# A change to a kernel

A Trainium2 kernel in raw Bass. Each change is traced through the code before it is run; then its result is given, and at the end why.

## The inputs

From the reference program:

~~~python
D_MODEL = 1024
BATCH = 1
SEQ = 1024
DEPTH = 1
DEC_BATCH = 8
DEC_SEQ = 16
PAST_LEN = 512
CHUNK = 64
MIX_W = D_MODEL // 2
N_BRANCH = 4
CONV_W = 4
EPS = 1e-6
S5_GROUP = 16
S5_GROUPS = MIX_W // S5_GROUP
S5_STATE = 64
GDN_HEADS = 4
GDN_DK = MIX_W // GDN_HEADS
GDN_DV = MIX_W // GDN_HEADS
LRU_BLOCKS = 8
LRU_BW = MIX_W // LRU_BLOCKS
LRU_C = 8.0
SSD_HEADS = 8
SSD_HEADDIM = MIX_W // SSD_HEADS
SSD_GROUPS = 2
SSD_STATE = 128
SSD_CONV_DIM = MIX_W + 2 * SSD_GROUPS * SSD_STATE
N_EXPERTS = 16
N_EXPERT_GROUPS = 4
EXPERTS_PER_GROUP = N_EXPERTS // N_EXPERT_GROUPS
TOP_K = 2
D_EXPERT = D_MODEL // 2
MOE_BLOCK = 128
IN_SPLITS = (MIX_W, 3 * MIX_W, MIX_W, GDN_HEADS, GDN_HEADS, MIX_W, MIX_W, MIX_W, SSD_CONV_DIM, SSD_HEADS, N_BRANCH * D_MODEL)
IN_COLS = sum(IN_SPLITS)
kernel_name = 'hybrid_streaming_encoder_step'
~~~

The reference program's inputs, by name, type and shape:

~~~text
x_prompt: float32 [1, 1024, 1024]
x_sample: float32 [8, 16, 1024]
c_prompt: float32 [1, 1024]
c_sample: float32 [8, 1024]
state_s5_re: float32 [1, 8, 32, 64]
state_s5_im: float32 [1, 8, 32, 64]
state_gdn: float32 [1, 8, 4, 128, 128]
cache_gdn_conv: float32 [1, 8, 3, 1536]
state_lru: float32 [1, 8, 512]
cache_lru_conv: float32 [1, 8, 3, 512]
state_ssd: float32 [1, 8, 8, 64, 128]
cache_ssd_conv: float32 [1, 8, 3, 1024]
norm_mix_w: float32 [1, 1024]
norm_moe_w: float32 [1, 1024]
norm_final_w: float32 [1024]
w_ada: float32 [1, 1024, 6144]
b_ada: float32 [1, 6144]
w_in: float32 [1, 1024, 9232]
s5_a_re: float32 [1, 32, 64]
s5_a_im: float32 [1, 32, 64]
s5_b_re: float32 [1, 32, 64, 16]
s5_b_im: float32 [1, 32, 64, 16]
s5_c_re: float32 [1, 32, 16, 64]
s5_c_im: float32 [1, 32, 16, 64]
s5_log_dt: float32 [1, 32]
s5_d: float32 [1, 512]
s5_w_glu: float32 [1, 512, 512]
gdn_conv_w: float32 [1, 4, 1536]
gdn_a_log: float32 [1, 4]
gdn_dt_bias: float32 [1, 4]
gdn_norm_w: float32 [1, 128]
lru_conv_w: float32 [1, 4, 512]
lru_conv_b: float32 [1, 512]
lru_w_a: float32 [1, 8, 64, 64]
lru_b_a: float32 [1, 512]
lru_w_x: float32 [1, 8, 64, 64]
lru_b_x: float32 [1, 512]
lru_lambda: float32 [1, 512]
ssd_conv_w: float32 [1, 4, 1024]
ssd_conv_b: float32 [1, 1024]
ssd_a_log: float32 [1, 8]
ssd_dt_bias: float32 [1, 8]
ssd_d: float32 [1, 8]
ssd_norm_w: float32 [1, 512]
w_branch: float32 [1, 4, 512, 1024]
w_out: float32 [1, 1024, 1024]
router_w: float32 [1024, 16]
router_bias: float32 [16]
moe_w_gate: float32 [1, 16, 1024, 512]
moe_w_up: float32 [1, 16, 1024, 512]
moe_w_down: float32 [1, 16, 512, 1024]
~~~

## The kernel

This version passes the check below. Parts that the changes do not touch are left out, as marked.

~~~python
from contextlib import ExitStack
import numpy as np
import concourse.bass as bass
from concourse import mybir
F32 = mybir.dt.float32
ALU = mybir.AluOpType
ACT = mybir.ActivationFunctionType
AX = mybir.AxisListType
P = 128
D = 1024
KD = D // P
NP_TOK, NSEQ, SLEN = 1024, 8, 16
T = NP_TOK + NSEQ * SLEN
N3 = T // 3
NT = T // P
MIX = D // 2
KM = MIX // P
GH, SH = 4, 8
NE = 16
BLK = 128
NB = -(-(2 * T + NE * (BLK - 1)) // BLK)
EPS = 1e-6
Q5 = 8
NQ = T // Q5
# ... lines 25 to 28 left out
ROUND = 12582912.0
# ... lines 30 to 45 left out
def plan_tiles():
# ... lines 47 to 61 left out
    names += [x for m in range(4) for x in (("lru_r", m, 0), ("lru_i", m, 1))]
    names += merge(2)
# ... lines 64 to 71 stand in the diff
        at[(name, m)] = (s, count[s])
        count[s] += 1
    return at
FILL = plan_tiles()
def plan_loads():
# ... lines 77 to 88 left out
    add(("ua", 0), ("s5_bc", 0), ("glu", 0))
    merge(0)
# ... lines 91 to 96 stand in the diff
def slot_count(a, g):
    n = 0
# ... lines 99 to 111 left out
def build(nc, A):
    with ExitStack() as ctx:
        def sb(name, shape):
            return ctx.enter_context(nc.sbuf_tensor(name, shape, F32))
        def sem(name):
            return ctx.enter_context(nc.semaphore(name))
# ... lines 118 to 123 left out
        hist = sb("hist", [P, 24 * 24])
# ... lines 125 to 133 left out
        ARENA = 46080
        arena = sb("arena", [P, ARENA])
        psum = ctx.enter_context(nc.psum_tensor("psum", [P, 8 * 512], F32))
        def cut(start, n):
            assert start + n <= ARENA
            return arena[:, start:start + n]
        W = [cut(0, 4096), cut(4096, 4096)]
        AW = [cut(at, 4096) for at in (0, 4096, 8192, 12288, 17408, 31232)]
        HT = cut(8192, KD * T).rearrange("p (k t) -> p k t", k=KD)
        Y = cut(17408, KM * T).rearrange("p (k t) -> p k t", k=KM)
        R0 = 22016
        MRG0 = 36864
        merged = cut(MRG0, KD * T).rearrange("p (k t) -> p k t", k=KD)
        X = cut(R0, KD * T).rearrange("p (k t) -> p k t", k=KD)
        def bank(b, n=512, w=1):
            return psum[:, 512 * b:512 * b + n]
        def pset(s):
            return psum[:, 1536 * s:1536 * (s + 1)].rearrange("p (b c) -> p b c", b=3)[:, :, 0:N3]
        def tri3(ap):
            return ap.rearrange("p (b c) -> p b c", b=3)
        def c_(name, a=0, n=None):
            o, w = CST[name]
            return cst[:, o + a:o + a + (w if n is None else n)]
        def v_(name, a=0, n=1):
            return vec[:, VEC[name][0] + a:VEC[name][0] + a + n]
        ident, ones = c_("ident"), c_("ones")
        mod3 = mod[:, :].rearrange("p (m s) -> p m s", s=9)
# ... lines 161 to 167 stand in the diff
        s_dve = sem("s_dve"); s_act = sem("s_act")
        s_phase = sem("s_phase")
        s_aw = [sem("s_aw%d" % i) for i in range(6)]
        s_cond = sem("s_cond"); s_ada = sem("s_ada"); s_mod = sem("s_mod")
        s_sq = sem("s_sq"); s_sq_used = sem("s_sq_used"); s_root = sem("s_root"); s_h = sem("s_h"); s_recip = sem("s_recip")
        s_cb = sem("s_cb"); s_conv = sem("s_conv")
        r_z = sem("r_z"); r_l = sem("r_l"); r_sg = sem("r_sg")
        s_sig = sem("s_sig"); s_acc = sem("s_acc")
        s_out = sem("s_out"); s_pstate = sem("s_pstate")
        c_bc = sem("c_bc"); c_cols = sem("c_cols"); c_diff = sem("c_diff"); c_exp = sem("c_exp")
        c_gram = sem("c_gram"); c_tok = sem("c_tok"); c_ops = sem("c_ops"); c_lk = sem("c_lk"); c_p = sem("c_p")
        c_ps = sem("c_ps"); c_d = sem("c_d"); c_x = sem("c_x"); c_w = sem("c_w"); c_nw = sem("c_nw"); c_u = sem("c_u")
        c_us = sem("c_us"); c_o = sem("c_o"); c_os = sem("c_os"); c_ut = sem("c_ut"); c_um = sem("c_um")
        c_s = sem("c_s"); c_ss = sem("c_ss")
        d_bc = sem("d_bc"); d_diff = sem("d_diff"); d_exp = sem("d_exp"); d_ops = sem("d_ops"); d_y = sem("d_y")
        d_ys = sem("d_ys"); d_bm = sem("d_bm"); d_s = sem("d_s"); d_ss = sem("d_ss"); d_gated = sem("d_gated")
        l_sp = sem("l_sp"); l_col = sem("l_col"); l_a = sem("l_a"); l_m = sem("l_m"); l_b = sem("l_b"); l_done = sem("l_done")
        a_mag = sem("a_mag"); a_th = sem("a_th"); a_sin = sem("a_sin"); a_u = sem("a_u"); a_wb = sem("a_wb")
        a_wt = sem("a_wt"); a_wc = sem("a_wc"); a_uc = sem("a_uc"); a_v = sem("a_v"); a_ve = sem("a_ve")
# ... lines 187 to 195 stand in the diff
        e_st = [sem("e_st%d" % i) for i in range(2)]
        f_y = [sem("f_y%d" % i) for i in range(2)]; f_f = sem("f_f"); f_t = sem("f_t"); f_x = sem("f_x")
        class Steps:
            def __init__(self, eng, own):
# ... lines 200 to 203 left out
            def then(self, ins, s=None):
                s = self.own if s is None else s
                self.tell(ins, s)
                self.eng.wait_ge(s, self.n[s.name])
        def end_phase(eng, n):
            eng.drain().then_inc(s_phase, 1)
            eng.wait_ge(s_phase, 3 * (n + 1))
        def wait_fill(eng, name, m):
            s, k = FILL[(name, m)]
            eng.wait_ge(s_fill[s], k + 1)
            return s
        def freed(eng, name, m):
            s, k = FILL[(name, m)]
            eng.wait_ge(s_free[s], k + 1)
        def wait_load(eng, a, g):
            s = SLOT[(a, g)]
            eng.wait_ge(s_w[s], 16 * slot_count(a, g))
            return W[s]
        block = ctx.enter_context(nc.Block())
# ... lines 223 to 263 left out
        assert Rs + CAW + T + 1024 + NQ + 2 * P <= MRG0
        sB4 = rows[:, 0:1024].rearrange("p (w q r c) -> p w q r c", w=2, q=4, c=32)
        sLAST = [small[:, 256 + 36 * w:292 + 36 * w].rearrange("p (q b) -> p q b", b=9) for w in range(4)]
        st = [cut(Rl + i * T, T) for i in range(4)]
# ... lines 268 to 274 stand in the diff
        btab = cut(G0 + 144 * 8, NB * NB)
        cmpA, cmpB = cut(31232, 576), cut(31232 + 576, 576)
        ones_row, mask_row, cum_row = cut(E0, T), cut(E0 + 2 * T, T), cut(E0 + 3 * T, T)
        htok = [cut(17408, D), cut(18432, D)]
        INT = mybir.dt.int32
        w12 = hist[:, 0:18].rearrange("p (k c) -> p k c", k=2)
        posf, posi = hist[:, 20:38], hist[:, 40:58].bitcast(INT)
        idxi = hist[:, 60:60 + NB].bitcast(INT)
        ecol = hist[0:16, 100:110]
# ... lines 284 to 290 stand in the diff
        xT = [cut(14336, D), cut(15360, D)]
        esg, ehid, ehT = cut(16384, 512), cut(16896, 512), cut(17408, 512)
        yb = [cut(17920, D), cut(18944, D)]
        yg = [[cut(12288 + 1024 * (2 * i + k), D) for k in range(2)] for i in range(2)]
        ff = [cut(16384, D), cut(17408, D)]
# ... lines 296 to 302 stand in the diff
        colK, colW, colL = small[:, 116:124], small[:, 124:132], small[:, 132:196]
        nexpa = small[0:16, 200:201]
        S5N = ["dt", "mag", "th", "sin", "cos", "den", "fre", "fim", "t0", "t1", "lre", "lim", "c1", "s1"]
# ... lines 306 to 310 left out
        def over(ap, n):
            return ap.unsqueeze(2).to_broadcast([ap.shape[0], ap.shape[1], n])
        def by(ap, n):
            return ap.unsqueeze(1).to_broadcast([ap.shape[0], n, ap.shape[1]])
        sq_no, sq_reader, root_no = {}, {}, {}
# ... lines 316 to 322 stand in the diff
                if i < terms - 1:
# ... lines 324 to 329 left out
        def pe_tile(pe, name, m, w, src, K):
            s, k = FILL[(name, m)]
            if k >= 1:
                pe.wait_ge(s_free[s], k)
# ... lines 334 to 338 left out
        def pe_group(pe, name, g, src, K, per):
            w = wait_load(pe, name, g).rearrange("p (m k c) -> p m k c", m=4096 // (K * P), k=K)
            for m in range(per):
                pe_tile(pe, name, per * g + m, w[:, m], src, K)
        def pe_sumsq(pe, name, m, sq):
            s, k = FILL[(name, m)]
            if k >= 1:
                pe.wait_ge(s_free[s], k)
            terms = sq_no[(name, m)]
            for i, q in enumerate(terms):
                pe.wait_ge(s_sq, q + 1)
                for n in range(3):
                    last = nc.tensor.matmul(pset(s)[:, n, :], ones, sq[q % 2][:, n * N3:(n + 1) * N3],
                                            start=(i == 0), stop=(i == len(terms) - 1))
                last.then_inc(s_sq_used if i < len(terms) - 1 else s_fill[s], 1)
        def act_sumsq(act, name, m, sq, srcs):
            for q, src in zip(sq_no[(name, m)], srcs):
                if q >= 2:
                    act.wait_ge(*sq_reader[q - 2])
                nc.scalar.activation(sq[q % 2], src, ACT.Square).then_inc(s_sq, 1)
        def act_root(St, name, m, dst, scale):
            s = wait_fill(St.eng, name, m)
            if root_no[(name, m)] >= 1:
                St.eng.wait_ge(s_recip, root_no[(name, m)])
            nc.scalar.activation(tri3(dst), pset(s), ACT.Sqrt, bias=c_("eps"), scale=scale).then_inc(s_free[s], 1)
        def dve_recip(V, name, m, rs, rt):
            freed(V.eng, name, m)
            V.then(nc.vector.reciprocal(rs, rt), s_recip)
        def dve_norm(V, x, h, aw, sh):
            for k in range(KD):
                V.then(nc.vector.tensor_tensor(h[:, k, :], x[:, k, :], V.rs, ALU.mult))
                nc.vector.tensor_scalar(h[:, k, 0:NP_TOK], h[:, k, 0:NP_TOK], aw[:, k, 0:1], sh[:, k, 0:1],
                                        ALU.mult, ALU.add)
                hs = seqs(h[:, k, :])
                V.then(nc.vector.tensor_tensor(hs, hs, over(aw[:, k, 1:9], SLEN), ALU.mult))
                V.then(nc.vector.tensor_tensor(hs, hs, over(sh[:, k, 1:9], SLEN), ALU.add),
                       s_h if k == KD - 1 else None)
        def cb_seq(c):
            return c[:, 3 + NP_TOK:CW].rearrange("p (b t) -> p b t", t=3 + SLEN)
        def act_conv_in(St, name, m, n, c):
# ... lines 379 to 381 left out
            ps, d = pset(s), c[n % 2]
# ... lines 383 to 393 left out
        def dve_conv(V, n, c, dst, wname, wt, ntile, bias=None):
# ... lines 395 to 413 left out
        MERGES = [1, 3, 2, 0]
# ... lines 415 to 423 left out
        def act_merge(act, k):
            at = MERGES.index(k) * KD
            for m in range(KD):
                s = wait_fill(act, "gate%d" % k, m)
                if at + m >= 2:
                    act.wait_ge(s_acc, at + m - 1)
                nc.scalar.activation(tri3(mg_sig[m % 2]), pset(s), ACT.Sigmoid).then_inc(s_free[s], 1)
        def dve_merge(V, k):
            for m in range(KD):
                freed(V.eng, "gate%d" % k, m)
                s = wait_fill(V.eng, "br%d" % k, m)
                dst = merged[:, m, :] if k == MERGES[0] else mg_tmp
                nc.vector.tensor_tensor(tri3(dst), tri3(mg_sig[m % 2]), pset(s), ALU.mult).then_inc(s_free[s], 1)
                freed(V.eng, "br%d" % k, m)
                if k == MERGES[0]:
                    V.eng.sem_inc(s_acc, 1)
# ... lines 440 to 459 stand in the diff
        def store_block(sp, j):
            sp.wait_ge(e_ya, j + 1)
            sp.wait_ge(e_yd, j + 1)
            sp.dma_start(y_rows[j * BLK:(j + 1) * BLK, :], yb[j % 2]).then_inc(e_st[j % 2], 16)
        @block.sync
        def _(sp):
            for dst, name in ((cst, "cst"), (vec, "vec"), (cond, "cT"), (hist, "hist"), (wrows, "wrows"), (wrouter, "wrouter")):
                sp.dma_start(dst[:, :], A[name]).then_inc(s_const, 16)
            for g, a in enumerate(ADA_SLOT):
                if g == ADA_EARLY:
                    sp.dma_start(X, A["xT"]).then_inc(s_x, 16)
                if a in ADA_SLOT[:g]:
                    sp.wait_ge(s_ada, g - ADA_SLOT[:g][::-1].index(a))
                sp.dma_start(AW[a], A["ada"][g]).then_inc(s_aw[a], 16)
            before = {a: ("ada", g) for g, a in enumerate(ADA_SLOT) if a < 2}
            for a, g, s in LOADS:
                if s in before:
# ... lines 477 to 479 left out
                    elif pa == "gdn_state":
                        sp.wait_ge(c_ss, NC7)
                        sp.dma_start(A["gdn_p"], cS).then_inc(s_pstate, 16)
                        sp.wait_ge(c_ss, NC7 + GH)
                        sp.dma_start(A["gdn_s"], W[s]).then_inc(s_pstate, 16)
                        sp.wait_ge(s_pstate, 32)
                    elif pa == "ssd_state":
                        sp.wait_ge(d_ss, NC7)
                        sp.dma_start(A["ssd_p"], dH).then_inc(s_pstate, 16)
                        sp.wait_ge(d_ss, NC7 + NSEQ)
                        sp.dma_start(A["ssd_s"], W[s]).then_inc(s_pstate, 16)
                        sp.wait_ge(s_pstate, 64)
                    elif pa == "lru_w":
                        sp.wait_ge(s_phase, 3 * 10)
                    elif pa == "s5_bc":
                        sp.wait_ge(s_phase, 3 * 12)
# ... lines 496 to 498 left out
                sp.dma_start(W[s], A[a][g]).then_inc(s_w[s], 16)
# ... lines 500 to 516 stand in the diff
                other = sp.value_load(eint[:, 3, j:j + 1], min_val=0, max_val=WSET)
                if j:
                    sp.wait_ge(e_d, j)
                sp.dma_start(arena[:, bass.ds(other, 12288)], A["moe"][bass.ds(nxt, 1)].rearrange("a p c -> (a p) c"),
                             cond=(new > 0)).then_inc(e_w[j % 2], 16)
                if j:
# ... lines 523 to 529 stand in the diff
            sp.wait_ge(s_out, 16 * 4)
        @block.tensor
        def _(pe):
            pe.wait_ge(s_const, 16 * 6)
# ... lines 534 to 544 left out
            pe.wait_ge(s_h, 1)
            s, k = FILL[("rows", 0)]
            pe.wait_ge(s_free[s], k) if k else None
            wr = wrows[:, :].rearrange("p (k c) -> p k c", k=KD)
# ... lines 549 to 562 left out
            for c in range(NT):
                t0 = c * P
                sample = c == NC7
                ck = lambda m: QKV[:, m, t0:t0 + P]
                hs = [slice(h * P, (h + 1) * P) for h in range(GH)]
# ... lines 568 to 664 left out
            for c in range(NT):
                t0 = c * P
# ... lines 667 to 730 left out
            for i in range(4):
# ... lines 732 to 739 left out
                for w in range(2):
                    for q in range(4):
                        dst = bank(2 + 2 * w + q // 2)[:, NQ * (q % 2):NQ * (q % 2 + 1)]
# ... lines 743 to 750 left out
                for q in range(4):
                    dst = psum[:, 256 * q:256 * (q + 1)]
# ... lines 753 to 759 left out
                for q in range(4):
# ... lines 761 to 763 left out
                    for h in range(2):
                        dst = bank(6 + j % 2)[:, NQ * h:NQ * (h + 1)]
# ... lines 766 to 774 left out
            for m in range(4):
                pe_tile(pe, "glu", m, wg[:, m], U, KM)
# ... lines 777 to 803 stand in the diff
            pe.wait_ge(m_pos, 1)
            for c in range(NT):
# ... lines 806 to 814 stand in the diff
                    pe.wait_ge(e_xc, j)
                for k in range(KD):
                    last = nc.tensor.transpose(bank(2 + k // 4)[:, P * (k % 4):P * (k % 4 + 1)],
                                               xg[j % 2][:, k * P:(k + 1) * P], ident)
                last.then_inc(e_xt, 1)
            turn_block(0)
            for j in range(NB):
# ... lines 822 to 845 left out
                for n in range(2):
                    for k in range(4):
                        last = nc.tensor.matmul(bank(6 + n), ehT[:, k * P:(k + 1) * P],
# ... lines 849 to 855 stand in the diff
                    pe.wait_ge(f_x, c - 1)
                for k in range(KD):
# ... lines 858 to 866 stand in the diff
            act.wait_ge(s_const, 16 * 6)
            S.then(nc.scalar.activation(cond[:, :], cond[:, :], ACT.Silu), s_cond)
            act.wait_ge(s_x, 16)
# ... lines 870 to 889 left out
            for c in range(NT):
# ... lines 891 to 896 left out
                for n in range(2 * LEV0[c], 2 * (LEV0[c] + LEV[c])):
                    f = n % 2
                    act.wait_ge(c_p, n + 1)
                    nc.scalar.activation(cPS[:, 256 * f:256 * (f + 1)], bank(7 * f)[:, 0:256], ACT.Copy).then_inc(c_ps, 1)
                act.wait_ge(c_u, c + (2 if sample else 1))
                nc.scalar.activation(cU, bank(7 if sample else 4), ACT.Copy).then_inc(c_us, 1)
# ... lines 903 to 988 left out
            for i in range(4):
# ... lines 990 to 992 left out
                nc.scalar.activation(wb[:, 1024:2048], psum[:, 2048:3072], ACT.Copy).then_inc(a_wc, 1)
# ... lines 994 to 996 left out
                for w, x0 in ((0, "s5_x0r"), (1, "s5_x0i")):
                    v = sV[w].rearrange("p (b q n) -> p b q n", b=2, q=2)
                    ps = psum[:, 1024 * (w + 1):1024 * (w + 2)].rearrange("p (b c) -> p b c", b=2)[:, :, 0:2 * NQ]
                    ps = ps.rearrange("p b (q n) -> p b q n", q=2)
# ... lines 1001 to 1026 left out
            for m in range(4):
                s = wait_fill(act, "glu", m)
                nc.scalar.activation(tri3(st[m]), pset(s), ACT.Sigmoid).then_inc(s_free[s], 1)
# ... lines 1030 to 1048 stand in the diff
                    act.wait_ge(e_u, j - 1)
                nc.scalar.activation(xT[j % 2], psum[:, 1024:2048], ACT.Copy).then_inc(e_xc, 1)
            act_turned(0)
            for j in range(NB):
# ... lines 1053 to 1059 left out
                if j >= 2:
                    act.wait_ge(e_st[j % 2], 16 * (j // 2))
# ... lines 1062 to 1089 stand in the diff
                for k in range(2):
                    pool.indirect_dma_start(out=yg[c % 2][k], out_offset=None, in_=y_rows,
                                            in_offset=bass.IndirectOffsetOnAxis(
                                                ap=posi[:, NT * k + c:NT * k + c + 1], axis=0)).then_inc(f_y[c % 2], 16)
        @block.vector
        def _(dve):
            V = Steps(dve, s_dve)
            tt, ts, stt = nc.vector.tensor_tensor, nc.vector.tensor_scalar, nc.vector.scalar_tensor_tensor
            dve.wait_ge(s_const, 16 * 6)
# ... lines 1099 to 1105 left out
            dve.wait_ge(s_x, 16)
# ... lines 1107 to 1113 left out
            ts(tri3(rowt[0][0:16]), pset(s)[0:16], v_("dtb")[0:16], None, ALU.add).then_inc(s_free[s], 1)
            freed(dve, "rows", 0)
            dve.sem_inc(r_z, 1)
# ... lines 1117 to 1135 left out
            for c in range(NT):
                t0 = c * P
# ... lines 1138 to 1204 left out
            for c in range(NT):
                t0 = c * P
# ... lines 1207 to 1326 left out
            for n in (1, 2, 4):
# ... lines 1328 to 1330 left out
                tmp = small[:, 256:256 + 16 * n].rearrange("p (j l) -> p j l", l=n)
# ... lines 1332 to 1431 left out
            for m in range(4):
                freed(dve, "glu", m)
                V.then(tt(Y[:, m, :], U[:, m, :], st[m], ALU.mult), a_gs)
# ... lines 1435 to 1450 stand in the diff
                s4 = src.rearrange("p (n j) -> p n j", j=4)
                si, sj = s4.unsqueeze(2).to_broadcast([P, n, 4, 4]), s4.unsqueeze(3).to_broadcast([P, n, 4, 4])
# ... lines 1453 to 1473 left out
            def pick_both(dst, src):
                V.then(tt(rtmp, src, first1, ALU.mult))
                V.then(nc.vector.reduce_sum(dst[:, 0, :], hd(rtmp, 9), axis=AX.X))
                V.then(tt(rsel, src, picked, ALU.mult))
                V.then(tt(rsel, rsel, rtmp, ALU.subtract))
# ... lines 1479 to 1485 stand in the diff
            V.then(ts(ecol[:, 1:2], ecol[:, 0:1], ROUND, None, ALU.subtract), m_nblk)
            dve.wait_ge(m_start, 1)
            V.then(tt(ecol[:, 2:3], bank(7)[0:16, 200:201], ecol[:, 1:2], ALU.add))
            V.then(ts(ecol[:, 3:4], bank(7)[0:16, 200:201], float(BLK), -1.0, ALU.mult, ALU.add))
            V.then(ts(cum_row[0:16], cum_row[0:16], ecol[:, 3:4], None, ALU.add))
            V.then(ts(cmpB[0:16, 0:NB], c_("block")[0:16], ecol[:, 2:3], None, ALU.is_ge), m_pos)
# ... lines 1492 to 1506 stand in the diff
            V.then(nc.vector.tensor_tensor_scan(erow[:, 3, :], erow[:, 4, :], erow[:, 2, :], 0.0, ALU.mult, ALU.add))
            V.then(ts(erow[:, 4, :], erow[:, 3, :], 0.5, -0.25, ALU.mult, ALU.add))
            V.then(ts(erow[:, 4, :], erow[:, 4, :], ROUND, None, ALU.add))
            V.then(ts(erow[:, 4, :], erow[:, 4, :], ROUND, None, ALU.subtract))
# ... lines 1511 to 1521 stand in the diff
                if j:
# ... lines 1523 to 1525 left out
                nc.vector.tensor_copy(ehT, bank(4)).then_inc(e_htc, 1)
                dve.wait_ge(e_d, j + 1)
# ... lines 1528 to 1534 stand in the diff
                if c >= 2:
                    dve.wait_ge(f_t, c - 1)
                V.then(ts(ff[c % 2], yg[c % 2][0], w12[:, 0, c:c + 1], None, ALU.mult))
# ... lines 1538 to 1542 left out
                if c < NT - 1:
                    V.then(tt(hd(ftmp, 8), hd(p8, 8), over(mod3[:, 40:48, 0], P), ALU.mult))
                else:
# ... lines 1546 to 1556 stand in the diff
def _constants():
    c = np.zeros((P, NCST), np.float32)
# ... lines 1559 to 1682 left out
~~~

## The check

Each version is built for the chip and then run in the instruction-level simulator with its race detector on. The run must end, and the outputs must be finite and agree with the reference within bounds. A version can fail by a data race, a semaphore race, a deadlock, NaN or inf, wrong values, a read of memory that it has not written, or a refusal by the build. The simulator fills memory that was never written with NaN and refuses most reads of bytes that still belong to an earlier tile.

## Change 1, to the kernel above

~~~diff
--- before.py
+++ after.py
@@ -64,8 +64,6 @@
     names += [("ua", m, m % 2) for m in range(4)]
     names += [("glu", m, m % 2) for m in range(4)]
     names += merge(0)
-    names += [("out", m, m % 2) for m in range(KD)]
-    names += [("ss_moe", 0, 0)]
     names += [("ss_final", 0, 0)]
     count, at = [0, 0], {}
     for name, m, s in names:
@@ -91,6 +89,7 @@
     add(("out", 0), ("out", 1))
     return loads
 LOADS = plan_loads()
+SLICES = [2, 0, 1]
 ADA_SLOT = [0, 1, 2, 3, 4, 5, 0, 1, 4, 5, 0, 1]
 ADA_EARLY = 4
 SLOT = {(a, g): s for a, g, s in LOADS}
@@ -161,7 +160,9 @@
         amul3 = amul[:, :].rearrange("p (w m s) -> p w m s", w=2, s=9)
         def seqs(ap):
             return ap[:, NP_TOK:T].rearrange("p (b t) -> p b t", t=SLEN)
-        s_const = sem("s_const"); s_x = sem("s_x"); s_xr = sem("s_xr")
+        s_const = sem("s_const"); s_x = sem("s_x"); s_xr = [sem("s_xr%d" % i) for i in range(3)]
+        o_fill = sem("o_fill"); o_free = sem("o_free"); o_x = sem("o_x"); o_sq = sem("o_sq"); o_acc = sem("o_acc")
+        o_ss = sem("o_ss"); o_root = sem("o_root"); o_rs = sem("o_rs"); o_mul = sem("o_mul"); o_h = sem("o_h"); o_lg = sem("o_lg"); o_lgc = sem("o_lgc")
         s_w = [sem("s_w%d" % i) for i in range(2)]
         s_fill = [sem("s_fillA"), sem("s_fillB")]
         s_free = [sem("s_freeA"), sem("s_freeB")]
@@ -187,9 +188,9 @@
         a_ca = sem("a_ca"); a_k = sem("a_k"); a_dd = sem("a_dd"); a_s = sem("a_s"); a_y = sem("a_y")
         a_g = sem("a_g"); a_gs = sem("a_gs"); a_mask = sem("a_mask"); a_fin = sem("a_fin")
         m_r = sem("m_r"); m_sc = sem("m_sc"); m_mask = sem("m_mask"); m_maskt = sem("m_maskt"); m_nblk = sem("m_nblk")
-        m_start = sem("m_start"); m_pos = sem("m_pos"); m_post = sem("m_post"); m_posi = sem("m_posi"); m_tab = sem("m_tab")
-        m_ht = sem("m_ht"); m_htok = sem("m_htok"); m_hst = [sem("m_hst%d" % i) for i in range(2)]; m_zero = sem("m_zero"); m_idz = sem("m_idz")
-        m_scat = sem("m_scat"); m_idl = sem("m_idl"); m_idt = sem("m_idt"); m_idx = sem("m_idx")
+        m_start = sem("m_start"); m_pos = sem("m_pos"); m_post = sem("m_post"); m_tab = sem("m_tab")
+        m_ht = sem("m_ht"); m_htok = sem("m_htok"); m_hst = [sem("m_hst%d" % i) for i in range(2)]; m_iota = sem("m_iota")
+        m_e0 = sem("m_e0"); m_at = sem("m_at"); m_oj = sem("m_oj"); m_or = sem("m_or"); m_idt = sem("m_idt"); m_idx = sem("m_idx")
         e_w = [sem("e_w%d" % i) for i in range(2)]; e_x = [sem("e_x%d" % i) for i in range(2)]
         e_xt = sem("e_xt"); e_xc = sem("e_xc"); e_g = sem("e_g"); e_u = sem("e_u"); e_sg = sem("e_sg"); e_hid = sem("e_hid")
         e_ht = sem("e_ht"); e_htc = sem("e_htc"); e_d = sem("e_d"); e_ya = sem("e_ya"); e_yd = sem("e_yd")
@@ -268,7 +269,12 @@
         E0 = 35328
         sq_e = [cut(E0, T), cut(E0 + T, T)]
         rs_e, rt_e = cut(E0 + 2 * T, T), cut(E0 + 3 * T, T)
-        res_tmp = cut(31232, P)
+        osq = [cut(31232 + N3 * i, N3) for i in range(2)]
+        oacc = [cut(31232 + N3 * (2 + i), N3) for i in range(2)]
+        ors, ort = cut(31232 + N3 * 4, N3), cut(31232 + N3 * 5, N3)
+        olg = cut(31232 + N3 * 6, N3)
+        res_tmp = cut(31232 + N3 * 7, P)
+        assert 31232 + N3 * 7 + P <= MRG0
         G0 = E0 + 4 * T + P
         scores, rsel, rank, picked, weight, first1, rtmp = [cut(G0 + 144 * i, 144) for i in range(7)]
         grp = cut(G0 + 144 * 7, 36 * 4)
@@ -284,7 +290,12 @@
         erow = hist[0:1, 120:120 + 8 * NB].rearrange("p (a j) -> p a j", j=NB)
         eint_at = hist[0:1, 540:540 + NB].bitcast(INT).rearrange("p (a j) -> p a j", j=NB)
         eint = hist[0:1, 400:400 + 4 * NB].bitcast(INT).rearrange("p (a j) -> p a j", j=NB)
-        islot = cut(G0 + 144 * 8 + NB * NB, BLK)
+        efirst = hist[0:1, 575:576].bitcast(INT)
+        lane = cut(G0 + 144 * 8 + NB * NB, BLK)
+        slot_j, slot_r = hist[:, 300:318], hist[:, 320:338]
+        at_j = cut(G0 + 144 * 8 + NB * NB + BLK, 18 * NB).rearrange("p (q j) -> p q j", j=NB)
+        at_r = cut(19456, 18 * BLK).rearrange("p (q r) -> p q r", r=BLK)
+        assert G0 + 144 * 8 + NB * NB + BLK + 18 * NB <= ARENA
         WSET = 31232
         wset = cut(0, 12288)
         xg = [cut(12288, D), cut(13312, D)]
@@ -296,7 +307,6 @@
         ftmp = cut(18432, D)
         h_rows = A["h_rows"]
         y_rows = A["y_rows"]
-        slot_token = A["slot_token"]
         mg_sig = [cut(R0, T), cut(R0 + T, T)]
         mg_tmp = cut(R0 + 2 * T, T)
         colG, colE, colB = small[:, 0:80], small[:, 96:112], small[:, 112:116]
@@ -316,7 +326,7 @@
         n_sq = used = 0
         for name, m, terms in ([("ss_mix", 0, KD)] + [("qkn", m, 1) for m in range(8)] +
                                [("gdn_ss", m, 1) for m in range(4)] + [("ssd_ss", 0, KM)] +
-                               [("ss_moe", 0, KD), ("ss_final", 0, KD)]):
+                               [("ss_final", 0, KD)]):
             root_no[(name, m)] = len(root_no)
             sq_no[(name, m)] = list(range(n_sq, n_sq + terms))
             for i in range(terms):
@@ -440,20 +450,24 @@
                     V.n[s_acc.name] = V.n.get(s_acc.name, 0) + 1
                 else:
                     V.then(nc.vector.tensor_tensor(merged[:, m, :], merged[:, m, :], mg_tmp, ALU.add), s_acc)
-        def dve_residual(V, name, m, gate, tmp):
-            s = wait_fill(V.eng, name, m)
-            ps, x = pset(s), X[:, m, :]
-            g = mod3[:, gate + m, :]
-            xa = x[:, 0:2 * N3].rearrange("p (b t) -> p b t", b=2)
-            nc.vector.scalar_tensor_tensor(out=xa, in0=ps[:, 0:2, :], scalar=g[:, 0:1], in1=xa, op0=ALU.mult, op1=ALU.add)
-            xb = x[:, 2 * N3:NP_TOK]
-            nc.vector.scalar_tensor_tensor(out=xb, in0=ps[:, 2, 0:NP_TOK - 2 * N3], scalar=g[:, 0:1], in1=xb,
-                                           op0=ALU.mult, op1=ALU.add)
-            t = tmp[:, 0:P].rearrange("p (b t) -> p b t", t=SLEN)
-            nc.vector.tensor_tensor(t, ps[:, 2, NP_TOK - 2 * N3:N3].rearrange("p (b t) -> p b t", t=SLEN),
-                                    over(g[:, 1:9], SLEN), ALU.mult).then_inc(s_free[s], 1)
-            freed(V.eng, name, m)
-            V.then(nc.vector.tensor_tensor(seqs(x), seqs(x), t, ALU.add))
+        def dve_residual(V, u, n, m):
+            V.eng.wait_ge(o_fill, u + 1)
+            ps, x = bank(u % 4), X[:, m, n * N3:(n + 1) * N3]
+            g = mod3[:, 16 + m, :]
+            if n < 2:
+                V.then(nc.vector.scalar_tensor_tensor(out=x, in0=ps[:, 0:N3], scalar=g[:, 0:1], in1=x,
+                                                      op0=ALU.mult, op1=ALU.add), o_x)
+                V.eng.sem_inc(o_free, 1)
+                return
+            w = NP_TOK - 2 * N3
+            xs = x[:, w:N3].rearrange("p (b t) -> p b t", t=SLEN)
+            t = res_tmp.rearrange("p (b t) -> p b t", t=SLEN)
+            V.then(nc.vector.tensor_tensor(t, ps[:, w:N3].rearrange("p (b t) -> p b t", t=SLEN),
+                                           over(g[:, 1:9], SLEN), ALU.mult))
+            V.then(nc.vector.scalar_tensor_tensor(out=x[:, 0:w], in0=ps[:, 0:w], scalar=g[:, 0:1], in1=x[:, 0:w],
+                                                  op0=ALU.mult, op1=ALU.add))
+            V.eng.sem_inc(o_free, 1)
+            V.then(nc.vector.tensor_tensor(xs, xs, t, ALU.add), o_x)
         LEV = [7] * 8 + [4]
         LEV0 = [7 * c for c in range(9)]
         NC7 = NT - 1
@@ -500,17 +514,17 @@
                 before[s] = (a, g)
                 if a == "out" and g == 1:
                     sp.wait_ge(s_phase, 3 * 13)
-                    sp.dma_start(X, A["xT"]).then_inc(s_xr, 16)
-            sp.wait_ge(m_zero, 1)
-            sp.dma_start(slot_token.rearrange("(p j) o -> p (j o)", p=P), cmpB[:, 0:NB]).then_inc(m_idz, 16)
+                    for n in SLICES:
+                        sp.dma_start(X[:, :, n * N3:(n + 1) * N3], A["xT"][:, :, n * N3:(n + 1) * N3]).then_inc(s_xr[n], 16)
             for c in range(NT):
-                sp.wait_ge(m_htok, c + 1)
-                sp.dma_start(h_rows[c * P:(c + 1) * P, :], htok[c % 2]).then_inc(m_hst[c % 2], 16)
-            sp.wait_ge(m_scat, 16 * 18)
-            sp.dma_start(islot[0:NB, :], slot_token.rearrange("(j p) o -> j (p o)", p=BLK)).then_inc(m_idl, 16)
-            sp.wait_ge(s_phase, 3 * 15)
-            e0 = sp.value_load(eint[:, 0, 0:1], min_val=0, max_val=NE - 1)
+                t0 = N3 * SLICES[c // 3] + P * (c % 3)
+                sp.wait_ge(m_htok, 2 * c + 2)
+                sp.dma_start(h_rows[t0:t0 + P, :], htok[c % 2]).then_inc(m_hst[c % 2], 16)
+            sp.wait_ge(m_e0, 1)
+            e0 = sp.value_load(efirst, min_val=0, max_val=NE - 1)
+            sp.wait_ge(m_ht, 2 * NT)
             sp.dma_start(wset, A["moe"][bass.ds(e0, 1)].rearrange("a p c -> (a p) c")).then_inc(e_w[1], 16)
+            sp.wait_ge(m_tab, 1)
             for j in range(NB - 1):
                 nxt = sp.value_load(eint[:, 1, j:j + 1], min_val=0, max_val=NE - 1)
                 new = sp.value_load(eint[:, 2, j:j + 1], min_val=0, max_val=1)
@@ -523,7 +537,7 @@
                     store_block(sp, j - 1)
             store_block(sp, NB - 2)
             store_block(sp, NB - 1)
-            sp.wait_ge(s_phase, 3 * 18)
+            sp.wait_ge(s_phase, 3 * 16)
             sp.dma_start(A["yT"], HT).then_inc(s_out, 16)
             for name, t in (("hist_out", hist_out), ("s5_out", s5_out), ("lru_out", lru_out)):
                 sp.dma_start(A[name], t[:, :]).then_inc(s_out, 16)
@@ -777,27 +791,64 @@
             end_phase(pe, 11)
             pe_merge(pe, 0)
             end_phase(pe, 12)
-            pe_group(pe, "out", 0, merged, KD, 4)
-            pe_group(pe, "out", 1, merged, KD, 4)
-            end_phase(pe, 13)
-            pe_sumsq(pe, "ss_moe", 0, sq_e)
-            pe.wait_ge(s_h, 2)
+            wo = [wait_load(pe, "out", g).rearrange("p (m k c) -> p m k c", m=4, k=KD) for g in range(2)]
+            def out_unit(u, n, m):
+                if u >= 4:
+                    pe.wait_ge(o_free, u - 3)
+                for k in range(KD):
+                    last = nc.tensor.matmul(bank(u % 4)[:, 0:N3], wo[m // 4][:, m % 4, k, :], merged[:, k, n * N3:(n + 1) * N3],
+                                            start=(k == 0), stop=(k == KD - 1))
+                last.then_inc(o_fill, 1)
+            def slice_norm(i):
+                pe.wait_ge(o_acc, KD * (i + 1))
+                if i:
+                    pe.wait_ge(o_lgc, i)
+                nc.tensor.matmul(bank(4)[:, 0:N3], ones, oacc[i % 2], start=True, stop=True).then_inc(o_ss, 1)
             wr = wrouter[:, :].rearrange("p (k c) -> p k c", k=KD)
-            for c in range(NT):
+            def slice_logits(i):
+                n = SLICES[i]
+                pe.wait_ge(o_h, KD * (i + 1))
                 for k in range(KD):
-                    last = nc.tensor.matmul(bank(7)[:, 16 * c:16 * c + 16], HT[:, k, c * P:(c + 1) * P], wr[:, k, :],
+                    last = nc.tensor.matmul(bank(4)[0:16, 0:N3], wr[:, k, :], HT[:, k, n * N3:(n + 1) * N3],
                                             start=(k == 0), stop=(k == KD - 1))
-            last.then_inc(m_r, 1)
-            for c in range(NT):
-                if c >= 2:
-                    pe.wait_ge(m_htok, c - 1)
-                for k in range(KD):
-                    last = nc.tensor.transpose(bank(2 * (c % 2) + k // 4)[:, P * (k % 4):P * (k % 4 + 1)],
-                                               HT[:, k, c * P:(c + 1) * P], ident)
+                last.then_inc(o_lg, 1)
+            def slice_scores(i):
+                pe.wait_ge(o_lgc, i + 1)
+                for c in range(3):
+                    o = 16 * (3 * SLICES[i] + c)
+                    last = nc.tensor.transpose(bank(7)[:, o:o + 16], olg[0:16, P * c:P * (c + 1)], ident[0:16, 0:16])
+                last.then_inc(m_r, 1)
+            def half_rows(i, h):
+                u = 6 * i + h
+                t0 = N3 * SLICES[i] + P * (h // 2)
+                if u >= 2:
+                    pe.wait_ge(m_htok, u - 1)
+                for k in range(4):
+                    last = nc.tensor.transpose(bank(5 + u % 2)[:, P * k:P * (k + 1)], HT[:, 4 * (h % 2) + k, t0:t0 + P], ident)
                 last.then_inc(m_ht, 1)
+            for i, n in enumerate(SLICES):
+                for m in range(KD):
+                    out_unit(KD * i + m, n, m)
+                    if i and m == 1:
+                        slice_norm(i - 1)
+                    if i and m == 5:
+                        slice_logits(i - 1)
+                    if i and m == 6:
+                        slice_scores(i - 1)
+                    if i and m == 7:
+                        half_rows(i - 1, 0)
+                    if i == 2 and m < 5:
+                        half_rows(0, m + 1)
+            slice_norm(2)
+            for h in range(1, 6):
+                half_rows(1, h)
+            slice_logits(2)
+            slice_scores(2)
+            for h in range(6):
+                half_rows(2, h)
             pe.wait_ge(m_mask, 1)
             for c in range(NT):
-                last = nc.tensor.transpose(psum[0:16, 2048 + P * c:2048 + P * (c + 1)], picked[:, 16 * c:16 * c + 16], ident)
+                last = nc.tensor.transpose(psum[0:16, P * c:P * (c + 1)], picked[:, 16 * c:16 * c + 16], ident)
             last.then_inc(m_maskt, 1)
             pe.wait_ge(m_nblk, 1)
             nc.tensor.matmul(bank(7)[0:16, 200:201], c_("before")[0:16], ecol[:, 1:2], start=True, stop=True).then_inc(m_start, 1)
@@ -806,9 +857,13 @@
                 nc.tensor.transpose(bank(7)[:, 16 * c:16 * c + 16], cum_row[0:16, c * P:(c + 1) * P], ident[0:16, 0:16])
             nc.tensor.matmul(bank(7)[0:1, 256:256 + NB], ones[0:16, 0:1], cmpB[0:16, 0:NB],
                              start=True, stop=True).then_inc(m_post, 1)
-            pe.wait_ge(m_idl, 16)
-            nc.tensor.transpose(bank(4)[:, 0:NB], islot[0:NB, :], ident[0:NB, 0:NB]).then_inc(m_idt, 1)
-            end_phase(pe, 14)
+            pe.wait_ge(m_oj, 1)
+            for k in range(2):
+                pe.wait_ge(m_or, k + 1)
+                for q in range(NT * k, NT * (k + 1)):
+                    last = nc.tensor.matmul(bank(4)[:, 0:NB], at_r[:, q, :], at_j[:, q, :], start=(q == 0), stop=(q == 2 * NT - 1))
+            last.then_inc(m_idt, 1)
+            pe.wait_ge(m_at, 1)
             def turn_block(j):
                 pe.wait_ge(e_x[j % 2], 16 * (j // 2 + 1))
                 if j:
@@ -849,7 +904,7 @@
                                                 arena[:, bass.ds(at + (8192 + 1024 * k + 512 * n), 512)],
                                                 start=(k == 0), stop=(k == 3))
                 last.then_inc(e_d, 1)
-            end_phase(pe, 15)
+            end_phase(pe, 13)
             for c in range(NT):
                 pe.wait_ge(f_f, c + 1)
                 if c >= 2:
@@ -858,9 +913,9 @@
                     last = nc.tensor.transpose(bank(2 * (c % 2) + k // 4)[:, P * (k % 4):P * (k % 4 + 1)],
                                                ff[c % 2][:, k * P:(k + 1) * P], ident)
                 last.then_inc(f_t, 1)
-            end_phase(pe, 16)
+            end_phase(pe, 14)
             pe_sumsq(pe, "ss_final", 0, sq_e)
-            end_phase(pe, 17)
+            end_phase(pe, 15)
         @block.scalar
         def _(act):
             S = Steps(act, s_act)
@@ -1030,19 +1085,64 @@
             end_phase(act, 11)
             act_merge(act, 0)
             end_phase(act, 12)
-            end_phase(act, 13)
-            act_sumsq(act, "ss_moe", 0, sq_e, [X[:, k, :] for k in range(KD)])
-            act_root(S, "ss_moe", 0, rt_e, 1.0 / D)
-            act.wait_ge(m_r, 1)
-            nc.scalar.activation(scores, bank(7)[:, 0:144], ACT.Sigmoid).then_inc(m_sc, 1)
-            for c in range(NT):
-                act.wait_ge(m_ht, c + 1)
+            def act_squares(i):
+                for m in range(KD):
+                    q = KD * i + m
+                    act.wait_ge(o_x, q + 1)
+                    if m == 0:
+                        if i >= 2:
+                            act.wait_ge(o_ss, i - 1)
+                        dst = oacc[i % 2]
+                    else:
+                        if m >= 3:
+                            act.wait_ge(o_acc, q - 1)
+                        elif i:
+                            act.wait_ge(o_acc, KD * i)
+                        dst = osq[m % 2]
+                    nc.scalar.activation(dst, X[:, m, SLICES[i] * N3:(SLICES[i] + 1) * N3], ACT.Square).then_inc(o_sq, 1)
+            def act_slice_root(i):
+                act.wait_ge(o_ss, i + 1)
+                if i:
+                    act.wait_ge(o_rs, i)
+                nc.scalar.activation(ort, bank(4)[:, 0:N3], ACT.Sqrt, bias=c_("eps"), scale=1.0 / D).then_inc(o_root, 1)
+            def act_shift(i):
+                n = SLICES[i]
+                w = NP_TOK - 2 * N3 if n == 2 else N3
+                for k in range(KD):
+                    act.wait_ge(o_mul, KD * i + k + 1)
+                    h = HT[:, k, n * N3:n * N3 + w]
+                    nc.scalar.activation(h, h, ACT.Identity, bias=mod3[:, 24 + k, 0:1]).then_inc(o_h, 1)
+            def act_logits(i):
+                act.wait_ge(o_lg, i + 1)
+                if i:
+                    act.wait_ge(m_r, i)
+                nc.scalar.activation(olg[0:16], bank(4)[0:16, 0:N3], ACT.Copy).then_inc(o_lgc, 1)
+            def act_half(i, h):
+                u = 6 * i + h
+                c = u // 2
+                act.wait_ge(m_ht, u + 1)
                 if c >= 2:
                     act.wait_ge(m_hst[c % 2], 16 * (c // 2))
-                nc.scalar.activation(htok[c % 2], psum[:, 1024 * (c % 2):1024 * (c % 2 + 1)], ACT.Copy).then_inc(m_htok, 1)
-            act.wait_ge(m_hst[0], 16 * 5)
-            act.wait_ge(m_hst[1], 16 * 4)
-            end_phase(act, 14)
+                nc.scalar.activation(htok[c % 2][:, 512 * (h % 2):512 * (h % 2 + 1)], bank(5 + u % 2), ACT.Copy).then_inc(m_htok, 1)
+            act_squares(0)
+            for i in range(2):
+                act_slice_root(i)
+                act_shift(i)
+                act_squares(i + 1)
+                act_logits(i)
+                act_half(i, 0)
+                if i == 1:
+                    for h in range(1, 6):
+                        act_half(0, h)
+            act_slice_root(2)
+            for h in range(1, 6):
+                act_half(1, h)
+            act_shift(2)
+            act_logits(2)
+            act.wait_ge(m_r, 3)
+            nc.scalar.activation(scores, bank(7)[:, 0:144], ACT.Sigmoid).then_inc(m_sc, 1)
+            for h in range(6):
+                act_half(2, h)
             def act_turned(j):
                 act.wait_ge(e_xt, j + 1)
                 if j >= 2:
@@ -1062,28 +1162,24 @@
                 nc.scalar.activation(yb[j % 2][:, 0:512], bank(6), ACT.Copy).then_inc(e_ya, 1)
             for i in range(2):
                 act.wait_ge(e_st[i], 16 * (NB // 2))
-            end_phase(act, 15)
-            end_phase(act, 16)
+            end_phase(act, 13)
+            end_phase(act, 14)
             act_sumsq(act, "ss_final", 0, sq_e, [X[:, k, :] for k in range(KD)])
             act_root(S, "ss_final", 0, rt_e, 1.0 / D)
-            end_phase(act, 17)
+            end_phase(act, 15)
         @block.gpsimd
         def _(pool):
-            pool.wait_ge(s_const, 16 * 6)
-            pool.wait_ge(m_idz, 16)
-            pool.wait_ge(m_posi, 1)
-            for k in range(2):
-                for c in range(NT):
-                    pool.indirect_dma_start(out=slot_token, out_offset=bass.IndirectOffsetOnAxis(
-                        ap=posi[:, NT * k + c:NT * k + c + 1], axis=0),
-                        in_=c_("token", c, 1), in_offset=None).then_inc(m_scat, 16)
-            pool.wait_ge(s_phase, 3 * 15)
+            pool.wait_ge(o_fill, 3 * KD)
+            nc.gpsimd.iota(lane, [[1, BLK]], base=0, channel_multiplier=0, allow_small_or_imprecise_dtypes=True).then_inc(m_iota, 1)
+            pool.wait_ge(m_hst[0], 16 * 5)
+            pool.wait_ge(m_hst[1], 16 * 4)
+            pool.wait_ge(m_idx, 1)
             for j in range(NB):
                 if j >= 2:
                     pool.wait_ge(e_xt, j - 1)
                 pool.indirect_dma_start(out=xg[j % 2], out_offset=None, in_=h_rows, in_offset=bass.IndirectOffsetOnAxis(
                     ap=idxi[:, j:j + 1], axis=0)).then_inc(e_x[j % 2], 16)
-            pool.wait_ge(s_phase, 3 * 16)
+            pool.wait_ge(s_phase, 3 * 14)
             for c in range(NT):
                 if c >= 2:
                     pool.wait_ge(f_f, c - 1)
@@ -1435,16 +1531,34 @@
             end_phase(dve, 11)
             dve_merge(V, 0)
             end_phase(dve, 12)
-            dve.wait_ge(s_xr, 16)
-            for m in range(KD):
-                dve_residual(V, "out", m, 16, res_tmp)
-            end_phase(dve, 13)
-            dve_recip(V, "ss_moe", 0, rs_e, rt_e)
-            V.rs = rs_e
-            dve_norm(V, X, HT, amul3[:, 1], mod3[:, 24:32, :])
-            V.then(nc.vector.memset(cmpB[:, 0:NB], 0.0), m_zero)
+            def dve_slice_norm(i):
+                n = SLICES[i]
+                t0, w = n * N3, NP_TOK - 2 * N3 if n == 2 else N3
+                dve.wait_ge(o_root, i + 1)
+                V.then(nc.vector.reciprocal(ors, ort), o_rs)
+                if n == 2:
+                    xs, hs = X[:, :, NP_TOK:T], HT[:, :, NP_TOK:T]
+                    hq = hs.rearrange("p k (b t) -> p k b t", t=SLEN)
+                    V.then(tt(hs, xs, by(ors[:, w:N3], KD), ALU.mult))
+                    V.then(tt(hq, hq, amul3[:, 1, :, 1:9].unsqueeze(3).to_broadcast([P, KD, NSEQ, SLEN]), ALU.mult))
+                    V.then(tt(hq, hq, mod3[:, 24:32, 1:9].unsqueeze(3).to_broadcast([P, KD, NSEQ, SLEN]), ALU.add))
+                for k in range(KD):
+                    stt(out=HT[:, k, t0:t0 + w], in0=X[:, k, t0:t0 + w], scalar=amul3[:, 1, k, 0:1], in1=ors[:, 0:w],
+                        op0=ALU.mult, op1=ALU.mult).then_inc(o_mul, 1)
+            for i, n in enumerate(SLICES):
+                dve.wait_ge(s_xr[n], 16)
+                for m in range(KD):
+                    dve_residual(V, KD * i + m, n, m)
+                    dve.wait_ge(o_sq, KD * i + m + 1)
+                    if m:
+                        V.then(tt(oacc[i % 2], oacc[i % 2], osq[m % 2], ALU.add), o_acc)
+                    else:
+                        dve.sem_inc(o_acc, 1)
+                        V.n[o_acc.name] = V.n.get(o_acc.name, 0) + 1
+                    if i and m == 1:
+                        dve_slice_norm(i - 1)
+            dve_slice_norm(2)
             V.then(nc.vector.memset(ones_row[0:16], 1.0))
-            dve.wait_ge(m_idz, 16)
             dve.wait_ge(m_sc, 1)
             V.then(tt(hd(rsel, 9), hd(scores, 9), by(v_("rbias", 0, NE), 9), ALU.add))
             def ranks(dst, src, n):
@@ -1479,7 +1593,7 @@
                 V.then(nc.vector.reduce_sum(dst[:, 1, :], hd(rsel, 9), axis=AX.X))
             pick_both(w12, weight)
             dve.wait_ge(m_maskt, 1)
-            V.then(nc.vector.tensor_copy(mask_row[0:16], psum[0:16, 2048:2048 + T]))
+            V.then(nc.vector.tensor_copy(mask_row[0:16], psum[0:16, 0:T]))
             V.then(nc.vector.tensor_tensor_scan(cum_row[0:16], ones_row[0:16], mask_row[0:16], 0.0, ALU.mult, ALU.add))
             V.then(ts(ecol[:, 0:1], cum_row[0:16, T - 1:T], 1.0 / BLK, (BLK - 1.0) / BLK - 0.498, ALU.mult, ALU.add))
             V.then(ts(ecol[:, 0:1], ecol[:, 0:1], ROUND, None, ALU.add))
@@ -1492,15 +1606,19 @@
             dve.wait_ge(m_post, 1)
             V.then(nc.vector.tensor_copy(cmpA[:, 0:144], bank(7)[:, 0:144]))
             V.then(ts(erow[:, 0, :], bank(7)[0:1, 256:256 + NB], NE - 1.0, None, ALU.min))
+            V.then(nc.vector.tensor_copy(efirst, erow[:, 0, 0:1]), m_e0)
             pick_both(posf.rearrange("p (k c) -> p k c", k=2), cmpA[:, 0:144])
-            V.then(nc.vector.tensor_copy(posi, posf), m_posi)
-            ei, ej = erow[:, 0, :], erow[:, 0, :]
-            big = btab[0:1].rearrange("p (j i) -> p j i", i=NB)
-            V.then(tt(big, ei.unsqueeze(1).to_broadcast([1, NB, NB]), ej.unsqueeze(2).to_broadcast([1, NB, NB]), ALU.is_le))
-            V.then(stt(out=big, in0=big, scalar=100.0, in1=ei.unsqueeze(1).to_broadcast([1, NB, NB]),
-                       op0=ALU.mult, op1=ALU.add))
-            V.then(nc.vector.tensor_reduce(erow[:, 1, :], big, AX.X, ALU.min))
-            V.then(ts(erow[:, 1, :], erow[:, 1, :], NE - 1.0, None, ALU.min))
+            V.then(ts(slot_j, posf, 1.0 / BLK, 0.5 / BLK - 0.5, ALU.mult, ALU.add))
+            V.then(ts(slot_j, slot_j, ROUND, None, ALU.add))
+            V.then(ts(slot_j, slot_j, ROUND, None, ALU.subtract))
+            V.then(stt(out=slot_r, in0=slot_j, scalar=-float(BLK), in1=posf, op0=ALU.mult, op1=ALU.add))
+            V.then(tt(at_j, by(c_("block")[:, 0:NB], 2 * NT), over(slot_j, NB), ALU.is_equal))
+            a4 = at_j.rearrange("p (k c) j -> p k c j", k=2)
+            V.then(tt(a4, a4, c_("token").unsqueeze(1).unsqueeze(3).to_broadcast([P, 2, NT, NB]), ALU.mult), m_oj)
+            dve.wait_ge(m_iota, 1)
+            for k in range(2):
+                h = slice(NT * k, NT * (k + 1))
+                V.then(tt(at_r[:, h, :], by(lane, NT), over(slot_r[:, h], BLK), ALU.is_equal), m_or)
             V.then(nc.vector.memset(erow[:, 2, :], 1.0))
             V.then(tt(erow[:, 2, 1:NB], erow[:, 0, 1:NB], erow[:, 0, 0:NB - 1], ALU.not_equal))
             V.then(nc.vector.memset(erow[:, 4, :], 1.0))
@@ -1511,11 +1629,18 @@
             V.then(stt(out=erow[:, 4, :], in0=erow[:, 4, :], scalar=-2.0, in1=erow[:, 3, :], op0=ALU.mult, op1=ALU.add))
             V.then(ts(erow[:, 3, :], erow[:, 4, :], float(WSET), None, ALU.mult))
             V.then(ts(erow[:, 5, :], erow[:, 3, :], -1.0, float(WSET), ALU.mult, ALU.add))
-            V.then(nc.vector.tensor_copy(eint, erow[:, 0:4, :]))
-            V.then(nc.vector.tensor_copy(eint_at[:, 0, :], erow[:, 5, :]), m_tab)
+            V.then(nc.vector.tensor_copy(eint_at[:, 0, :], erow[:, 5, :]), m_at)
             dve.wait_ge(m_idt, 1)
             V.then(nc.vector.tensor_copy(idxi, bank(4)[:, 0:NB]), m_idx)
-            end_phase(dve, 14)
+            V.then(nc.vector.tensor_copy(posi, posf))
+            ei, ej = erow[:, 0, :], erow[:, 0, :]
+            big = btab[0:1].rearrange("p (j i) -> p j i", i=NB)
+            V.then(tt(big, ei.unsqueeze(1).to_broadcast([1, NB, NB]), ej.unsqueeze(2).to_broadcast([1, NB, NB]), ALU.is_le))
+            V.then(stt(out=big, in0=big, scalar=100.0, in1=ei.unsqueeze(1).to_broadcast([1, NB, NB]),
+                       op0=ALU.mult, op1=ALU.add))
+            V.then(nc.vector.tensor_reduce(erow[:, 1, :], big, AX.X, ALU.min))
+            V.then(ts(erow[:, 1, :], erow[:, 1, :], NE - 1.0, None, ALU.min))
+            V.then(nc.vector.tensor_copy(eint, erow[:, 0:4, :]), m_tab)
             for j in range(NB):
                 dve.wait_ge(e_sg, j + 1)
                 dve.wait_ge(e_u, j + 1)
@@ -1528,7 +1653,7 @@
                 if j >= 2:
                     dve.wait_ge(e_st[j % 2], 16 * (j // 2))
                 nc.vector.tensor_copy(yb[j % 2][:, 512:1024], bank(7)).then_inc(e_yd, 1)
-            end_phase(dve, 15)
+            end_phase(dve, 13)
             for c in range(NT):
                 for k in range(2):
                     dve.wait_ge(f_y[c % 2], 32 * (c // 2 + 1))
@@ -1546,11 +1671,11 @@
                     V.then(tt(ftmp.rearrange("p (k b t) -> p k b t", k=8, b=8), p8.rearrange("p (k b t) -> p k b t", k=8, b=8),
                               mod3[:, 40:48, 1:9].unsqueeze(3).to_broadcast([P, 8, 8, SLEN]), ALU.mult))
                 V.then(tt(xc, xc, hd(ftmp, 8), ALU.add), f_x)
-            end_phase(dve, 16)
+            end_phase(dve, 14)
             dve_recip(V, "ss_final", 0, rs_e, rt_e)
             for k in range(KD):
                 V.then(stt(out=HT[:, k, :], in0=X[:, k, :], scalar=v_("norm_final", k), in1=rs_e, op0=ALU.mult, op1=ALU.mult))
-            end_phase(dve, 17)
+            end_phase(dve, 15)
 def _outs():
     return {"yT": (P, KD, T), "hist_out": (P, 24 * 27), "s5_out": (P, 288), "lru_out": (P, 36),
             "gdn_p": (P, 512), "gdn_s": (P, 4096), "ssd_p": (P, 512), "ssd_s": (P, 4096)}
~~~

### Trace

1. Hunks in order:
   - `plan_tiles` loses "out" and "ss_moe". `SLICES = [2, 0, 1]` is added.
   - Semaphores: `s_xr` becomes three, and `o_*`, `m_iota`, `m_e0`, `m_at`, `m_oj`, `m_or` are new.
   - Buffers: `osq`, `oacc`, `ors`, `ort`, `olg`, `res_tmp` from 31232; `lane`, `at_j`, `at_r`, `slot_j`, `slot_r`, `efirst`.
   - `root_no`/`sq_no` lose "ss_moe". `dve_residual` works per unit on `bank(u % 4)`.
   - SP: X is loaded in three slices, `h_rows` stores are renumbered, and the weight prefetch waits on `m_e0` and `m_ht`.
   - PE: units use banks 0-3, norm and logits bank 4, row transposes banks 5-6, scores bank 7; one-hot matmuls replace the scatter.
   - ACT: squares, root, shift, logits and halves are interleaved. Pool: iota, then waits on `m_hst` and `m_idx`.
   - DVE: slice loop, `dve_slice_norm`, slot table; phases are renumbered to 13-15.

2. Space. N3 = 1152/3 = 384. X ends at 22016 + 9216 = 31232. `osq` takes 31232-32000, `oacc` 32000-32768, `ors` 32768, `ort` 33152, `olg` 33536, and `res_tmp` 33920-34048, below `MRG0` = 36864. `merged` begins there, so the out matmuls keep their operand. `at_r` is 19456 + 2304 = 21760, below X at 22016 and above `htok`, which ends at 19456.

3. Phases. Each engine closes 12, then 13, 14, 15. SP's X load waits `3 * 13`, which is the end of phase 12. Pool's `3 * 14` is the end of 13, and SP's final `3 * 16` is the end of 15. The renumbering is consistent.

4. PSUM reuse on PE. `out_unit` waits `o_free >= u - 3`. For u = 4, bank 0 needs unit 0 freed, count 1; that matches. For u = 23, count 20 means units 0-19 are freed, unit 19 being the last user of bank 3. In `dve_residual`, `V.then` completes the PSUM read before `V.eng.sem_inc(o_free, 1)`. The n = 2 path waits for both PSUM reads first. Banks 0-3 are safe.

5. First slice, i = 0, n = 2. DVE waits `s_xr[2] >= 16`, then for m = 0 does the residual and raises `o_x` to 1. ACT `act_squares(0)` waits `o_x >= 1`, writes `oacc[0]`, `o_sq` = 1. DVE passes `o_sq >= 1` and sets `o_acc` = 1. For m = 3, ACT waits `o_acc >= 2`: the add at m = 1 has released `osq[1]`. At m = 7 ACT waits 6. The slice ends with `o_x` = `o_sq` = `o_acc` = 8. No `dve_slice_norm` runs, because `if i and m == 1` is false.

6. Second slice, PE. Units 8 and 9 wait `o_free >= 5` and 6, both met. Then `slice_norm(0)` waits `o_acc >= 8`, met; its matmul into bank 4 reads `oacc[0]` and gives `o_ss` = 1.

7. Second slice, ACT. After `act_squares(0)` its program is `act_slice_root(0)`, `act_shift(0)`, `act_squares(1)`. The root waits `o_ss >= 1`, met, and gives `o_root` = 1. `act_shift(0)` at k = 0 runs `act.wait_ge(o_mul, KD * i + k + 1)`, that is `o_mul >= 1`. Who raises it? The only `.then_inc(o_mul, 1)` is in `dve_slice_norm`.

8. Second slice, DVE. At i = 1, m = 0: `s_xr[0]` arrives, `dve_residual(V, 8, 0, 0)` needs `o_fill >= 9`, met, and gives `o_x` = 9. Next is `dve.wait_ge(o_sq, KD * i + m + 1)`, so `o_sq >= 9`. Only `act_squares` raises `o_sq`; its count is 8 after slice 0. The ninth is the first instruction of `act_squares(1)`, placed after the whole of `act_shift(0)` on ACT.

9. Does anything let either side through? `dve_slice_norm(0)` is called at i = 1 only after the m = 1 body, hence after DVE has waited for `o_sq >= 9` and `o_sq >= 10`. ACT needs `o_mul >= 1` before it can issue the ninth square. The Trainium skill's architecture page gives each engine its own instruction stream, synchronized only through semaphores, and its PSUM page says the ScalarE and VectorE queues are strict FIFO. A later square therefore cannot pass the shift that waits ahead of it. The cycle is DVE on `o_sq` 9, ACT on `o_mul` 1, each held by the other. No count or timing alters it.

10. The rest stalls behind it. `o_free` stays at 9, so PE issues through u = 12 and stops at u = 13, which needs 10. Pool waits `o_fill >= 24`, and SP waits `m_htok >= 2`.

11. Anything earlier? Before the stall the new accesses are the X slices, banks 0-3, bank 4, `osq`, `oacc`, `res_tmp` and `ort`. X is read by ACT only after `o_x`. `oacc[0]` is read by PE after `o_acc` 8, and DVE has not begun on `oacc[1]`. `ort` is written once. The earlier users of 31232 onward end behind the phase 12 barrier. No race appears there.

12. Build legality. `V.then(tt(hq, ...))` uses three free dimensions, as the final token loop's broadcast over `[P, 8, 8, SLEN]` does. Matmul outputs are 384 fp32, inside one bank. The iota writes SBUF from Pool, and its engine and memory are legal. The listed semaphores stay under the 256 on the core, of which some are reserved. Nothing printed invites a refusal.

13. Later places, briefly. The `wset` load waits `m_ht >= 18`, and 3 × 6 halves give 18, so HT and W are free. `act_half` at c = 8 waits `m_hst[0] >= 64`, the stores of c = 0, 2, 4, 6. `at_r` is read by PE before the expert blocks overwrite that area. None of this is reached.

14. Weighing. The `o_sq`/`o_mul` cycle between DVE and ACT is certain on every schedule and comes at the first unit of the second slice, before any table or expert work. The expected result is a deadlock.

Verdict before the run: it deadlocks (chance of passing: 2 in 100).

### Result

The version deadlocked.

~~~text
DeadlockException: Deadlock detected!
simulate(): machine quiescent with 50 timeline(s) still parked — deadlock:
  core 0 I-148: parked on SemWait { wait: SyncWait { sync_type: semaphore, id: 216, ant_name: Some("m_htok"), wait_mode: sem_ge_imm, wait_value: Some(2), wait_reg: None }, receive_overhead_ns: 0 }
  core 0 I-15409: parked on SemWait { wait: SyncWait { sync_type: semaphore, id: 113, ant_name: Some("o_mul"), wait_mode: sem_ge_imm, wait_value: Some(1), wait_reg: None }, receive_overhead_ns: 8 }
  core 0 I-15900: parked on SemWait { wait: SyncWait { sync_type: semaphore, id: 105, ant_name: Some("o_fill"), wait_mode: sem_ge_imm, wait_value: Some(24), wait_reg: None }, receive_overhead_ns: 35 }
[cut]
~~~

## Why change 1 failed

Another version passed the same check. Against the failing version:

~~~diff
--- before.py
+++ after.py
@@ -1085,8 +1085,8 @@
             end_phase(act, 11)
             act_merge(act, 0)
             end_phase(act, 12)
-            def act_squares(i):
-                for m in range(KD):
+            def act_squares(i, m0, m1):
+                for m in range(m0, m1):
                     q = KD * i + m
                     act.wait_ge(o_x, q + 1)
                     if m == 0:
@@ -1124,16 +1124,25 @@
                 if c >= 2:
                     act.wait_ge(m_hst[c % 2], 16 * (c // 2))
                 nc.scalar.activation(htok[c % 2][:, 512 * (h % 2):512 * (h % 2 + 1)], bank(5 + u % 2), ACT.Copy).then_inc(m_htok, 1)
-            act_squares(0)
-            for i in range(2):
-                act_slice_root(i)
-                act_shift(i)
-                act_squares(i + 1)
-                act_logits(i)
-                act_half(i, 0)
-                if i == 1:
-                    for h in range(1, 6):
-                        act_half(0, h)
+            act_squares(0, 0, KD)
+            act_squares(1, 0, 2)
+            act_slice_root(0)
+            act_shift(0)
+            act_squares(1, 2, 6)
+            act_logits(0)
+            act_squares(1, 6, KD)
+            act_half(0, 0)
+            for m in range(KD):
+                act_squares(2, m, m + 1)
+                if m == 1:
+                    act_slice_root(1)
+                if m < 5:
+                    act_half(0, m + 1)
+                if m == 1:
+                    act_shift(1)
+                if m == 5:
+                    act_logits(1)
+            act_half(1, 0)
             act_slice_root(2)
             for h in range(1, 6):
                 act_half(1, h)
~~~

On ACT, `act_squares(0)` is followed by `act_slice_root(0)`, `act_shift(0)`, then `act_squares(i + 1)`. The shift waits `o_mul >= 1`, which is the line of I-15409. Only `dve_slice_norm` raises `o_mul`, and DVE calls `dve_slice_norm(0)` in slice 1 after the m = 1 body. By then it has waited `o_sq >= 9` and `o_sq >= 10`. Slice 0 leaves `o_sq` at 8, and the ninth and tenth squares stand behind the shift in ACT's program. DVE is likely parked on `o_sq >= 9`, since that line is cut. The rest follows: Pool waits `o_fill >= 24`, SP waits `m_htok >= 2`.

The repair issues `act_squares(1, 0, 2)` before `act_slice_root(0)` and `act_shift(0)`. In the last slice it puts `act_squares(2, m, m + 1)` for m = 0 and 1 before `act_slice_root(1)` and `act_shift(1)`. That removes the same cycle from both places where it stood, and is a real cure. The diff also moves `act_logits` and `act_half`, and those moves are needed. In the failing order `act_logits(0)` stands behind the whole of `act_squares(1)`, whose last square needs `o_x` 16 and so unit 15, while PE waits in `slice_scores(0)` for `o_lgc` 1 before it issues unit 15. Likewise `act_half(1, 0)`, which needs `m_ht` 7, stands ahead of `act_half(0, 1)`, while PE needs `m_htok` 2 for its fourth half.

The deciding rule comes from the code's order and wait values. The Trainium skill's big picture and PSUM pages add that each engine has its own stream and that the ScalarE and VectorE queues are FIFO. A chip would hang too (not run), because no timing can supply the ninth square.

The trace in hindsight. Steps 7 to 9 decided it: ACT needs `o_mul` 1, DVE needs `o_sq` 9, and `act_squares(0)` supplies only 8. Step 10's predictions for Pool and SP match the message exactly. Its PE stop at u = 13, which needs `o_free` 10 against 9, recounts correctly but lies in the cut part. Step 13 looked only briefly at the later code and missed the further ACT-PE cycles over `o_lgc` and `m_htok`, which this run never reached. Step 12 on build legality is borne out, as a program was built and ran. Step 13's later accesses were never reached in this run. The passing version, whose shown diff leaves those lines alone, went through them in the simulator.

To carry over. When one engine's work on slice i + 1 is interleaved with the finishing of slice i on another engine, list both programs in issue order. Check that every increment awaited before the producer's signal is issued ahead of the consumer's wait for that signal.
